# A change to a kernel

A Trainium2 kernel in raw Bass. Each change is traced through the code before it is run; then its result is given, and at the end why.

## The inputs

From the reference program:

~~~python
D_MODEL = 1024
BATCH = 1
SEQ = 256
DEPTH = 2
MEM_TOKENS = 256
HEAD_DIM = 64
MIX_WIDTH = D_MODEL
MEM_HEADS = 4
MEM_WIDTH = MEM_HEADS * HEAD_DIM
MAIN_WIDTH = MIX_WIDTH - MEM_WIDTH
S5_GROUP_DIM = 16
S5_GROUPS = MAIN_WIDTH // S5_GROUP_DIM
S5_STATE = 64
S5_DT_MIN = 0.001
S5_DT_MAX = 0.1
MOBA_HEADS = MAIN_WIDTH // HEAD_DIM
MOBA_KV_HEADS = 4
MOBA_GROUP = MOBA_HEADS // MOBA_KV_HEADS
KV_WIDTH = MOBA_KV_HEADS * HEAD_DIM
MOBA_BLOCK = 256
MOBA_TOP_BLOCKS = 3
MOBA_Q_CHUNK = 16
D_FF_DENSE = 256 * ((8 * D_MODEL // 3 + 255) // 256)
N_EXPERTS = 8
TOP_K = 2
D_FF_EXPERT = 7 * D_MODEL // 2
N_A_LAYERS = DEPTH // 2
RMS_EPS = 1e-6
NEG_INF = -1e30
kernel_name = "yoco_s5_moba_mem_moe_trunk"
~~~

The reference program's inputs, by name, type and shape:

~~~text
x: float32 [1, 256, 1024]
mem: float32 [1, 256, 1024]
l0_mix_norm: float32 [1024]
l0_w_in: float32 [1024, 1024]
l0_s5_lam_re: float32 [48, 64]
l0_s5_lam_im: float32 [48, 64]
l0_s5_log_dt: float32 [48]
l0_s5_b_re: float32 [48, 64, 16]
l0_s5_b_im: float32 [48, 64, 16]
l0_s5_c_re: float32 [48, 16, 64]
l0_s5_c_im: float32 [48, 16, 64]
l0_s5_d: float32 [768]
l0_s5_w_glu: float32 [768, 768]
l0_s5_b_glu: float32 [768]
l0_mem_norm: float32 [1024]
l0_w_mem_k: float32 [1024, 256]
l0_w_mem_v: float32 [1024, 256]
l0_mem_q_gain: float32 [64]
l0_mem_k_gain: float32 [64]
l0_w_out: float32 [1024, 1024]
l0_ffn_norm: float32 [1024]
l0_ffn_w_gate: float32 [1024, 2816]
l0_ffn_w_up: float32 [1024, 2816]
l0_ffn_w_down: float32 [2816, 1024]
kv_norm: float32 [1024]
kv_w_k: float32 [1024, 256]
kv_w_v: float32 [1024, 256]
kv_k_gain: float32 [64]
l1_mix_norm: float32 [1024]
l1_w_in: float32 [1024, 1024]
l1_moba_q_gain: float32 [64]
l1_mem_norm: float32 [1024]
l1_w_mem_k: float32 [1024, 256]
l1_w_mem_v: float32 [1024, 256]
l1_mem_q_gain: float32 [64]
l1_mem_k_gain: float32 [64]
l1_w_out: float32 [1024, 1024]
l1_ffn_norm: float32 [1024]
l1_moe_router: float32 [1024, 8]
l1_moe_w_gate: float32 [8, 1024, 3584]
l1_moe_w_up: float32 [8, 1024, 3584]
l1_moe_w_down: float32 [8, 3584, 1024]
~~~

## The kernel

This version passes the check below. Parts that the changes do not touch are left out, as marked.

~~~python
import math
import numpy as np
import concourse.bass as bass
from concourse import mybir
from contextlib import ExitStack
P = 128
T = 256
TM = T // P
D = 1024
KT = D // P
HD = 64
GROUPS, GDIM, NSTATE = 48, 16, 64
# ... lines 13 to 15 left out
CHUNKS = T // STEPS
NE, FFE = 8, 3584
# ... lines 18 to 26 left out
NFP = 3
HALF = SLOT // 2
NH = 6
G_MIX0, G_MEM0, G_FFN0, G_KV, G_MIX1, G_MEM1, G_FFN1, G_BGLU = (8 * n for n in range(8))
G_ROWS = 8 * 7 + 6
def trunk(nc, w, out):
    fp, f32r, i32 = mybir.dt.float32, mybir.dt.float32r, mybir.dt.int32
    ALU, ACT, AX = mybir.AluOpType, mybir.ActivationFunctionType, mybir.AxisListType
    ctx = ExitStack()
    with ctx:
        ctx.enter_context(nc.allow_non_contiguous_dma(reason="short head gain vectors"))
        sems = {}
        def S(name):
            if name not in sems:
                sems[name] = ctx.enter_context(nc.semaphore(name))
            return sems[name]
# ... lines 43 to 46 left out
        def at(off, *shape, rows=P, row0=0):
            n = int(np.prod(shape))
            assert off >= RING_END or off + n <= RING_END
            v = ring[row0:row0 + rows, off:off + n] if off < RING_END else work[row0:row0 + rows, off - RING_END:off - RING_END + n]
            if len(shape) == 2:
                v = v.rearrange("p (a b) -> p a b", a=shape[0])
            if len(shape) == 3:
                v = v.rearrange("p (a b c) -> p a b c", a=shape[0], b=shape[1])
            return v
# ... lines 56 to 64 left out
        XS = at(28672, TM, D)
        HS0 = 30720
        HS = at(HS0, TM, D)
        HT0 = 32768
        HT = at(HT0, KT, T)
        CT0 = 34816
        CT = at(CT0, KT, T)
        A0, B0, C0 = 36864, 43008, 49152
# ... lines 73 to 77 left out
        ident = take_c(P)
        iota = take_c(CAP)
        gT = take_c(G_ROWS)
# ... lines 81 to 84 left out
        ss = take_c(4)
        rs = take_c(4)
# ... lines 87 to 92 left out
        ROUT = take_c(KT, NE)
# ... lines 94 to 104 left out
        VX = at(CT0, 2, PAIRS, CHUNKS)
# ... lines 106 to 113 left out
        Xbd = at(B0 + 3072, 2, PAIRS, 64)
# ... lines 115 to 119 left out
        Dbc = misc(PAIRS, GDIM, rows=32)
        mask16 = misc(GDIM, rows=32)
        grow = misc(P, rows=G_ROWS)
        tr = cut(18432, 24576)
        lam_r, lam_i, ldt, edt = tr(P, rows=PAIRS), tr(P, rows=PAIRS), tr(2, rows=PAIRS), tr(2, rows=PAIRS)
        zr, zi, er, kk, rr, sn, cs = (tr(P, rows=PAIRS) for _ in range(7))
        fr, fi, t0, t1, t2 = (tr(P, rows=PAIRS) for _ in range(5))
        pw = tr(2, 8, P, rows=PAIRS)
        cm = tr(2, 8, P, rows=PAIRS)
        u0 = at(8192 + 3000, 4 * P, rows=PAIRS)
        u1 = at(8192 + 3000 + 512, 4 * P, rows=PAIRS)
        assert 3000 + 1024 <= SLOT
        MEMR = at(CT0, TM, D)
        MT = [at(12288, KT, T), at(14336, KT, T)]
        MKR = [at(8192 + 3000, TM, 256), at(C0 + 4 * T, TM, 256)]
        sqk = at(KX + 1536, 512)
        PB0, PT0, QT0 = at(HS0, 4, 2 * T), at(A0, 4, 2 * T), at(KX, 4, T, rows=HD)
        SIG = at(A0 + 4608, 2, T)
        def hi_lo(name, off, *shape):
            return nc.alloc_sbuf_tensor_at(name, [P, *shape], f32r, offset=BASE + 4 * off)
# ... lines 140 to 145 stand in the diff
        HID0 = at(B0 + 5120, 4, T)
        PT1, KVR, VKV, kTkv = at(A0, 4, 2 * T), at(A0 + 2048, TM, 256), at(A0 + 2560, TM, 256), at(A0 + 3072, 4, T)
        TRI, ONES = at(A0 + 4096, P), at(A0 + 4224, P)
        MSK = at(A0 + 5120, P)
        IDB, MSKB = (nc.alloc_sbuf_tensor_at(n_, [P, P], mybir.dt.bfloat16, offset=BASE + 4 * (A0 + o_))
                     for n_, o_ in (("ident_b", 5248), ("mask_b", 5312)))
        QT1, PB1 = at(B0, 8, T), at(B0 + 4096, 4, 2 * T)
        sq1 = at(B0 + 2048, D)
        HI = hi_lo("w_hi", HT0, NH, HALF)
        LO = [hi_lo(f"w_lo{n}", n * SLOT, SLOT) for n in range(NSLOT)]
        XG = hi_lo("xg_hl", C0, 2, KT, CAP)
        AT0 = hi_lo("at0_hl", C0 + 2 * KT * CAP, 2, 4, CAP)
        mo0 = HT0 + NH * HALF
        mo = cut(mo0, B0 + 6144)
        PICK, SG1 = mo(TM, CAP), mo(512)
        mo(2 * D + T)
        HID = SG1
        YRHL = hi_lo("yr_hl", mo0 + TM * CAP + 512, 2, D)
        PICKTR = hi_lo("pick_t", mo0 + TM * CAP + 512 + 2 * D, T)
        AT1 = hi_lo("at1_hl", mo0 + 3072, 2, 4, CAP)
        LG, SEL, RNK, EX, POS0 = (mo(TM, NE) for _ in range(5))
        CMP, CMP2, LOWER = mo(NE, NE), mo(NE, NE), mo(NE, NE)
# ... lines 168 to 191 left out
        FCH = [512] * 5 + [256]
# ... lines 193 to 247 left out
        def unit(pe, key, b, turn=None):
            n = uses[b]
            uses[b] += 1
            units[key] = (b, n)
            if turn is not None:
                pe.wait_ge(bank_free[b], turn.value(n, PER[b]))
            elif n:
                pe.wait_ge(bank_free[b], n)
            return PS[b]
        def ready(ins, key):
            ins.then_inc(bank_full[units[key][0]], 1)
        def got(eng, key, turn=None):
            b, n = units[key]
            eng.wait_ge(bank_full[b], n + 1 if turn is None else turn.value(n + 1, PER[b]))
            return PS[b]
        def free(ins, key):
            ins.then_inc(bank_free[units[key][0]], 1)
        def read_out(eng, key, turn=None):
            b, n = units[key]
            eng.wait_ge(bank_free[b], n + 1 if turn is None else turn.value(n + 1, PER[b]))
# ... lines 268 to 275 left out
        def part_free(eng, n, turn, key):
            if n in ends_bank:
                kind, c = ends_bank[n]
# ... lines 279 to 317 left out
        def _(pe):
            mm = nc.tensor.matmul
# ... lines 320 to 332 left out
            def wide(name, tag, h, ms, banks, xs, stage, ahead=None):
                if ms[0] == 0:
                    item(name)
                ws = weight_halves(name)
                ps = [unit(pe, (tag, h, m), b) for m, b in zip(ms, banks)]
                for k in range(KT):
                    if ahead:
                        ahead(k)
                    if ms[0] == 0 and k % 2 == 0:
                        pe.wait_ge(S(stage + "_lo"), 4 * h + k // 2 + 1)
                    for m, p in zip(ms, ps):
                        last = three(p[:, :], [x[:, k, m * P:(m + 1) * P] for x in xs],
                                     [w_[:, k * 512:(k + 1) * 512] for w_ in ws], k == 0, k == KT - 1)
                        if k == KT - 1:
                            ready(last, (tag, h, m))
                item_done[name] = item_done[name + "_hi"] = units[(tag, h, ms[-1])]
            def transpose(o, i, rows=P):
                return nc.tensor.transpose(o, i, ident[0:rows, 0:rows])
            def idle_products(b, n):
                pe.wait_ge(bank_free[b], uses[b])
                for _ in range(n):
                    mm(PS[b][:, 0:P], lhsT=ident, rhs=ident, start=True, stop=True)
            pe.wait_ge(S("ident"), 1)
# ... lines 356 to 374 left out
            def proj_half(name, src, tag, h, banks, cols=None, between=None):
                s = item(name)
                for m in range(TM):
                    p = unit(pe, (tag, h, m), banks[2 * h + m])
                    for k in range(KT):
# ... lines 380 to 383 left out
                        last = mm(p[:, :], lhsT=src[:, k, m * P:(m + 1) * P], rhs=s[:, k * 512:(k + 1) * 512],
                                  start=(k == 0), stop=(k == KT - 1))
                    ready(last, (tag, h, m))
                item_done[name] = units[(tag, h, TM - 1)]
            def proj_rows(names, src, tag, banks):
                for h, name in enumerate(names):
                    proj_half(name, src, tag, h, banks)
            idle_products(5, 12)
            proj_half("win0a", HT, "win0", 0, (0, 1, 2, 3), "xT0")
            for m in range(TM):
                pe.wait_ge(S(f"ld_mem{m}"), 16)
            for q in range(4):
                p = unit(pe, ("memT", q), 2 + q)
# ... lines 397 to 399 left out
                ready(last, ("memT", q))
            proj_half("win0b", HT, "win0", 1, (0, 1, 2, 3), None, {0: (6, cm, "cm"), 5: (7, pw, "pw")})
            pe.wait_ge(S("ld_c"), 64)
            for ri in range(2):
                p = unit(pe, ("cT", ri), 4 + ri)
# ... lines 405 to 416 stand in the diff
                    ready(last, (tag, m))
                item_done[name] = units[(tag, TM - 1)]
            for q in range(4):
                read_out(pe, ("memT", q))
            proj_kv("memkv0", MT[0], "mkv0", (4, 5))
            pe.wait_ge(S("u5_act"), STEPS // 2)
            pe.wait_ge(S("u5_dve"), STEPS // 2)
            for n in range(12):
                if n % 4 == 0:
                    p = unit(pe, ("Ug", n // 4), n // 4)
                    for a in range(16):
                        g = n * 4 + a
                        last = nc.tensor.transpose(p[:, a * CHUNKS:(a + 1) * CHUNKS], U5[:, g], ident[CHUNKS:2 * CHUNKS, CHUNKS:2 * CHUNKS])
                    ready(last, ("Ug", n // 4))
# ... lines 431 to 433 left out
                p = unit(pe, ("Bm", n), 4 + n % 2)
                for a in range(4):
                    last = transpose(p[:, a * P:(a + 1) * P], Wt[:, ri, jq * 4 + a])
                ready(last, ("Bm", n))
            for n in range(3):
                read_out(pe, ("Ug", n))
            vb = [unit(pe, ("V", n), n) for n in range(3)]
# ... lines 441 to 484 left out
            def attention(tag, heads, masked, pbuf, pt_sb, banks):
                LB, PB = banks
                ng = len(heads) // 2
                def logits(n):
                    ps = [unit(pe, (tag, "L", n, a), LB[2 * (n % 2) + a]) for a in range(2)]
                    for m in range(TM):
                        for a in range(2):
                            if masked(2 * n + a):
                                o = m * T + m * P
                                mm(ps[a][:, o:o + P], lhsT=IDB[:, :], rhs=MSKB[:, :], start=(m == 0), stop=False,
                                   skip_group_check=True)
# ... lines 496 to 515 left out
                def outs(n):
# ... lines 517 to 519 left out
                    for kt_ in range(TM):
                        for a in range(2):
                            m0 = P if kt_ and masked(2 * n + a) else 0
# ... lines 523 to 555 left out
            for n in range(6):
                s, n0, wn = (sa, n * P, 512) if n < 4 else (sb_, (n - 4) * P, 256)
                p = unit(pe, ("glu", n), 4 + n % 4)
                for k in range(6):
                    last = mm(p[:, 0:T], lhsT=s[:, k * wn + n0:k * wn + n0 + P], rhs=GT6[:, k], start=(k == 0), stop=(k == 5))
                ready(last, ("glu", n))
# ... lines 562 to 570 left out
            def state_space_and_memory(k):
                if k == 3:
                    ou(0)
                    fl(1)
                if k == 6:
                    ou(1)
                if k < 6:
# ... lines 578 to 605 stand in the diff
                if kind == "g" and j == 0:
                    hp = [unit(pe, ("h", c, f), f) for f in range(nf)]
                if kind == "d" and j == 0:
# ... lines 609 to 620 stand in the diff
                                ready(last, ("ffn", 2 * b + m))
                else:
# ... lines 623 to 628 stand in the diff
                                         [HTHL[:, x, k] for x in range(2)], h == 0 and k == 0, k == KT - 1,
                                         skip_group_check=True)
                            if h == 1 and k == KT - 1:
# ... lines 632 to 641 stand in the diff
                wide("win1a", "win1", 0, (m,), (m,), (HTHL[:, 0], HTLO1), "win1")
            pe.wait_ge(S("kv_rows"), 1)
            p = unit(pe, "kvT", 6)
            for i in range(2):
                for m in range(TM):
                    last = transpose(p[:, i * T + m * P:i * T + (m + 1) * P], KVR[:, m, i * P:(i + 1) * P])
            ready(last, "kvT")
            def win1b(m):
                wide("win1b", "win1", 1, (m,), (4 + m,), (HTHL[:, 0], HTLO1), "win1")
            def q_pairs(h, banks):
                for m in range(TM):
                    read_out(pe, ("win1", h, m))
                for b in range(2):
                    p = unit(pe, ("q1T", 2 * h + b), banks[b])
                    for i in range(2):
                        for m in range(TM):
                            c = (4 * h + 2 * b + i) * P
                            last = transpose(p[:, i * T + m * P:i * T + (m + 1) * P], HS[:, m, c:c + P])
                    ready(last, ("q1T", 2 * h + b))
            lg, fl, ou, ng = attention("a1", A1_HEADS, lambda h: h < 12, PB1, PT1, ((0, 1, 2, 3), (6, 7, 4, 5)))
# ... lines 662 to 672 left out
            for n in range(ng):
# ... lines 674 to 676 left out
                        read_out(pe, ("q1T", b))
                if n + 2 < ng:
                    lg(n + 2)
                if n == 0:
                    q_pairs(1, (4, 5))
# ... lines 682 to 700 stand in the diff
            pe.wait_ge(S("tri"), 3)
            p = unit(pe, "place", 5)
            for col, terms in ((0, ((TRI, 0),)), (1, ((ONES, 0), (TRI, 1))), (2, ((ONES, 0), (ONES, 1)))):
                for q, (mat, m) in enumerate(terms):
                    last = mm(p[:, col * NE:(col + 1) * NE], lhsT=mat, rhs=SEL[:, m],
                              start=(q == 0), stop=(q == len(terms) - 1), skip_group_check=True)
            ready(last, "place")
            y_base = [0, 0]
            def gather(turn, key):
                for b in range(2):
                    p = unit(pe, (key, "xg", b), 7 - b, turn)
                    for kk_ in range(4):
                        k = 4 * b + kk_
                        for m in range(TM):
                            last = mm(p[:, kk_ * CAP:(kk_ + 1) * CAP], lhsT=HS[:, m, k * P:(k + 1) * P],
                                      rhs=PICK[:, m], start=(kk_ == 0 and m == 0), stop=(m == TM - 1),
                                      skip_group_check=True)
                    ready(last, (key, "xg", b))
            def scatter(turn, key, bt, n, m):
                if n == 0 and m == 0:
                    for b in range(2):
                        pe.wait_ge(bank_free[4 + b], uses[4 + b] if bt is None else bt.value(y_base[b], 1))
                p = unit(pe, (key, "sc", n, m), 6 + m if bt is None else 7, bt)
                for x in range(2):
                    last = mm(p[:, :], lhsT=PICKTR[0:CAP, m * P:(m + 1) * P], rhs=YRHL[0:CAP, x, n * 512:(n + 1) * 512],
                              start=(x == 0), stop=(x == 1))
                ready(last, (key, "sc", n, m))
            def expert(turn, key):
# ... lines 729 to 739 left out
                for n in range(NPT):
# ... lines 741 to 774 left out
                    if n == GT_AT:
# ... lines 776 to 779 left out
                        for m in range(TM):
                            last = mm(p2[0:CAP, T:T + 1], lhsT=PICK[:, m], rhs=GWC[:, m], start=(m == 0), stop=(m == TM - 1),
                                      skip_group_check=True)
# ... lines 783 to 808 left out
        def _(sp):
# ... lines 810 to 813 left out
            def load_static(n):
                for dst, src in stream[n][1]:
                    sp.dma_start(dst(at(slot_of(n) * SLOT, SLOT)), src).then_inc(full[slot_of(n)], 16)
            for m in range(TM):
                sp.dma_start(XS[:, m], w["x"][0, m * P:(m + 1) * P, :]).then_inc(S(f"ld_x{m}"), 16)
            def load(dst, src, sem):
                sp.dma_start(dst, src).then_inc(S(sem), 16)
            for n in range(NA):
# ... lines 822 to 857 left out
                if NAMES[n] == "memkv1":
# ... lines 859 to 861 left out
                    for s in range(STEPS):
                        for m in range(TM):
                            sp.dma_start(U4[m * 16:(m + 1) * 16, s], HS[s:P:STEPS, m, 0:MAIN]).then_inc(S(f"u_step{s}"), 16)
            def load_expert(e, q):
                kind, c = items[q]
                slot = at(e_slot(q) * SLOT, SLOT)
                if kind == "d":
                    src = w["l1_moe_w_down"][bass.ds(e, 1), c * 512:(c + 1) * 512, :].rearrange("e (k p) n -> p (e k) n", p=P)
                    sp.dma_start(slot.rearrange("p (k n) -> p k n", n=D), src).then_inc(full[e_slot(q)], 16)
                else:
                    src = w["l1_moe_w_gate" if kind == "g" else "l1_moe_w_up"][bass.ds(e, 1), :, c * 512:(c + 1) * 512] \
                        .rearrange("e (k p) n -> p (e k) n", p=P)
                    sp.dma_start(slot.rearrange("p (k n) -> p k n", n=512), src).then_inc(full[e_slot(q)], 16)
# ... lines 875 to 895 left out
            for n, m in SC_AT.values():
                read_out(sp, (("main", "end"), "sc", n, m))
                sp.dma_start(out[0, m * P:(m + 1) * P, n * 512:(n + 1) * 512],
                             XS[:, m, n * 512:(n + 1) * 512]).then_inc(S("stored"), 16)
            with sp.If(over > 0):
# ... lines 901 to 903 left out
                sp.dma_start(out[0].rearrange("(m p) n -> p m n", p=P), XS).then_inc(S("stored_over"), 16)
# ... lines 905 to 907 left out
        def _(pool):
# ... lines 909 to 918 left out
            g.memset(mh, -0.5).then_inc(S("ident"), 1)
            pool.wait_ge(S("ident"), 1)
            def root(tag, n, src, dst, width):
                pool.wait_ge(S("ss_" + tag), n)
                link(g.tensor_scalar(src, src, 1.0 / width, EPS, ALU.mult, ALU.add))
                g.tensor_tensor(dst, src, mh[:, 0:src.shape[-1]], ALU.pow).then_inc(S("rs_" + tag), 1)
# ... lines 925 to 930 left out
            def complex_sums(dst, tag, n0, ops):
                for n in range(PAIRS // 2):
                    pool.wait_ge(S("prods"), 4 * (n0 + n + 1))
                    b = (n0 + n) % 2
                    for ri in range(2):
                        last = g.tensor_tensor(dst[:, ri, 2 * n:2 * n + 2], prod[:, b, 2 * ri].rearrange("p (j c) -> p j c", j=2),
# ... lines 937 to 939 left out
            complex_sums(Wt, "w", 0, (ALU.subtract, ALU.add))
# ... lines 941 to 946 left out
            complex_sums(CA, "ca", 12, (ALU.add, ALU.subtract))
# ... lines 948 to 952 left out
            g.memset(Tm, 0.0).then_inc(S("tm_zero"), 1)
            for jq in range(6):
                read_out(pool, ("K", jq))
            g.tensor_tensor(Kst[:, 0], Kst[:, 0], MD, ALU.add).then_inc(S("kst_d"), 1)
            root("mk1", 1, hss[:, 8:16], hrs[:, 8:16], HD)
# ... lines 958 to 970 stand in the diff
            link(g.memset(TRI, 1.0))
            g.memset(ONES, 1.0).then_inc(S("tri"), 1)
            link(g.memset(MSK, 0.0))
            g.affine_select(out=TRI, in_=TRI, compare_op=ALU.is_gt, fill=0.0, base=0,
                            pattern=[[1, P]], channel_multiplier=-1).then_inc(S("tri"), 1)
# ... lines 976 to 978 left out
            g.tensor_copy(IDB[:, :], ident).then_inc(S("mask_b"), 1)
            g.tensor_copy(MSKB[:, :], MSK).then_inc(S("mask_b"), 1)
            def out_weights(name, c0, n):
                hi_, lo_, x = weight_part(name, c0, n)
                link(g.tensor_copy(hi_, x))
                return g.tensor_tensor(lo_, x, hi_.bitcast(fp), ALU.subtract)
# ... lines 985 to 987 left out
            root("kvh", 1, hss[:, 0:8], hrs[:, 0:8], HD)
            for c in range(2, 4):
                out_weights("wout1a", c * PART, PART).then_inc(S("wout1_lo"), 1)
            root("q1a", 2, hss[:, 8:24], hrs[:, 8:24], HD)
# ... lines 992 to 998 stand in the diff
            root("f1", 2, ss[:, 0:2], rs[:, 0:2], D)
        @block.scalar
        def _(act):
            ac = nc.scalar.activation
            def load(dst, src, sem):
                act.dma_start(dst, src).then_inc(S(sem), 16)
# ... lines 1005 to 1007 left out
            for r, name in ((G_MIX0, "l0_mix_norm"), (G_MEM0, "l0_mem_norm"), (G_FFN0, "l0_ffn_norm"), (G_KV, "kv_norm"),
                            (G_MIX1, "l1_mix_norm"), (G_MEM1, "l1_mem_norm"), (G_FFN1, "l1_ffn_norm")):
                load(grow[r:r + 8, :], w[name].rearrange("(r p) -> r p", p=P), "ld_gains")
            load(grow[G_BGLU:G_BGLU + 6, :], w["l0_s5_b_glu"].rearrange("(r p) -> r p", p=P), "ld_gains")
            def square(src, tag, col, ld=None):
                for m in range(TM):
                    if ld:
                        act.wait_ge(S(f"{ld}{m}"), 16)
                    ac((at(12288, TM, D) if src is MEMR else HS)[:, m], src[:, m], ACT.Square,
                       accum_out=ss[:, col + m:col + m + 1]).then_inc(S("ss_" + tag), 1)
            def scale_rows(src, tag, col, done):
                act.wait_ge(S("rs_" + tag), 1)
                for m in range(TM):
                    ac(HS[:, m], src[:, m], ACT.Copy, scale=rs[:, col + m:col + m + 1]).then_inc(S(done), 1)
            square(XS, "x0", 2, "ld_x")
# ... lines 1023 to 1033 left out
            def gains_out(key, q, outs):
                p = got(act, (key, q))
                for dst, row in outs:
                    for a in range(2):
                        k = 2 * q + a
                        last = ac(dst[:, k], p[:, a * T:(a + 1) * T], ACT.Copy, scale=gT[:, row + k:row + k + 1])
                free(last, (key, q))
# ... lines 1041 to 1072 left out
            for n in range(3):
                p = got(act, ("V", n))
                dst, src = (VX[:, n, 0:16], p[:, :].rearrange("p (j c) -> p j c", c=CHUNKS)) if n < 2 else \
# ... lines 1076 to 1081 left out
            def mem_keys_out(l):
                for m in range(TM):
                    got(act, ("mkT", l, m))
                for m in range(TM):
                    p = got(act, ("mkT", l, m))
                    if l:
                        cp = ac(kT1[:, :, m * P:(m + 1) * P], p[:, 0:2 * P].rearrange("p (h t) -> p h t", h=2), ACT.Copy,
                                scale=gp[:, 1:2])
                    else:
                        cp = ac(kT0[:, :, m * P:(m + 1) * P], p[0:HD, :].rearrange("p (h t) -> p h t", h=4), ACT.Copy,
                                scale=gp[0:HD, 0:1])
                    free(cp, ("mkT", l, m))
# ... lines 1094 to 1136 left out
            for n in range(6):
# ... lines 1138 to 1144 left out
                if n in (3, 4):
                    for c in range(2 * (n - 3), 2 * (n - 3) + 2):
                        weights_hi("wout0a", "wout0", c)
            for n in range(2):
                pt_out("m0", n, PT0, lambda h: False)
            for c in range(4):
                weights_hi("wout0b", "wout0", c)
            def cols_out(tag, outs):
                for q in (1, 3):
                    gains_out("T" + tag, q, outs)
            def norm(tag, col, parts, rows=True):
                for key in parts:
                    read_out(act, key)
                square(XS, tag, col)
                if tag == "f0":
                    mem_keys_out(1)
                if rows:
                    scale_rows(XS, tag, col, "rows_" + tag)
            def f_hi(n):
                kind, c, j = fparts[n]
                it = NAMES.index(f"{kind}{c}")
                if j == 0:
                    act.wait_ge(full[slot_of(it)], need[it])
                if n >= NFP:
                    f_free(act, n - NFP)
                ac(FPART[:, n % NFP, 0], at(slot_of(it) * SLOT + j * PART, PART), ACT.Copy).then_inc(S("f_hi"), 1)
            act.wait_ge(S("ct0"), 6)
            for n in range(2):
# ... lines 1173 to 1208 stand in the diff
                    last = ac(HTHL[:, 0, k], p[:, a * T:(a + 1) * T], ACT.Copy, scale=gT[:, G_MIX1 + k:G_MIX1 + k + 1])
                last.then_inc(S("ht1_hi"), 1)
            for c in range(4):
                weights_hi("win1a", "win1", c)
            act.wait_ge(S("rs_kv"), 1)
            kv_out("kv", 2, lambda m: KVR[:, m], lambda m: VKV[:, m])
            for c in range(4):
                weights_hi("win1b", "win1", c)
            def win1_out(h, m):
                p = got(act, ("win1", h, m))
                free(ac(HS[:, m, h * 512:(h + 1) * 512], p[:, :], ACT.Copy, scale=rs[:, 2 + m:3 + m]), ("win1", h, m))
            def q_pairs_out(b):
                p = got(act, ("q1T", b))
                free(ac(QT1[:, 2 * b:2 * b + 2], p[:, :].rearrange("p (h t) -> p h t", h=2), ACT.Copy), ("q1T", b))
# ... lines 1223 to 1228 left out
            free(cp, "kvT")
# ... lines 1230 to 1232 left out
            for n in range(2):
                softmax("a1", n, PB1, lambda h: h < 12, A1_HEADS)
            win1_out(1, 1)
            for n in range(ng):
                pt_out("a1", n, PT1, lambda h: h < 12)
                if n == 0:
# ... lines 1239 to 1246 stand in the diff
                if j == 0:
                    act.wait_ge(full[e_slot(q)], q_turn.weights(e_need(q)))
                ac(w_hi(n), at(e_slot(q) * SLOT + j * HALF, HALF), ACT.Copy).then_inc(S("hi"), 1)
            for n in range(3):
                hi(n, Turn(0, 0))
            act.wait_ge(S("rt_d"), 1)
            ac(EX, LG, ACT.Exp).then_inc(S("rt_e"), 1)
            def xg_out(turn, key):
                for b in range(2):
                    p = got(act, (key, "xg", b), turn)
                    for a in range(4):
                        k = 4 * b + a
                        last = ac(XG[:, 0, k], p[:, a * CAP:(a + 1) * CAP], ACT.Copy, scale=gT[:, G_FFN1 + k:G_FFN1 + k + 1])
                    last.then_inc(S("hi_small"), 1)
            def expert(turn, key):
                later = Turn(turn.i + 1, turn.start)
                for s in range(NPT):
# ... lines 1264 to 1267 left out
                    if k < NPT and k % 2 == 1 and items[k // 2][0] == "g":
                        c = items[k // 2][1]
                        p = got(act, (key, "gu", c, 0), turn)
                        free(ac(SG1[0:CAP], p[0:CAP, :], ACT.Silu), (key, "gu", c, 0))
# ... lines 1272 to 1300 left out
        def _(dve):
# ... lines 1302 to 1308 left out
            tt, tsc = v.tensor_tensor, v.tensor_scalar
# ... lines 1310 to 1331 left out
            tsc(t0, rr, -1.0, None, ALU.mult).then_inc(S("ang"), 1)
            dve.wait_ge(S("ang"), 1)
            link(tt(t0, t0, rr, ALU.max))
            tsc(kk, t0, -1.0, math.pi / 2, ALU.mult, ALU.add).then_inc(S("ang"), 1)
# ... lines 1336 to 1369 left out
            tsc(t0[0:1, 0:1], t0[0:1, 0:1], 1.0, None, ALU.mult).then_inc(S("s5_cm"), 1)
            tsc(t1[0:1, 0:1], t1[0:1, 0:1], 1.0, None, ALU.mult).then_inc(S("s5_pw"), 1)
# ... lines 1372 to 1388 left out
            def head_norm(rows, nh, tag, c0, sq, done):
# ... lines 1390 to 1395 left out
                v.tensor_reduce(out=hss[:, c0:c0 + nh], in_=sqv[:, 0:nh], axis=AX.X, op=ALU.add).then_inc(S("ss_" + tag), 1)
# ... lines 1397 to 1429 left out
            for n, (a, b) in enumerate(((hg[:, 0:1], hg[:, 1:2]), (hg[:, 2:3], hg[:, 3:4]), (hg[:, 4:5], hgk))):
                tsc(gp[:, n:n + 1], a, b, SCALE, ALU.mult, ALU.mult).then_inc(S("gp"), 1)
# ... lines 1432 to 1469 left out
            def weights_lo(name, stage, h, c):
                dve.wait_ge(S(stage + "_hi"), 4 * h + c + 1)
                hi_, lo_, x = weight_part(name, c * PART, PART)
                tt(lo_, x, hi_.bitcast(fp), ALU.subtract).then_inc(S(stage + "_lo"), 1)
# ... lines 1474 to 1484 left out
            for n in range(6):
# ... lines 1486 to 1492 left out
                tt(CT[:, n], SIG[:, n % 2], GT6[:, n], ALU.mult).then_inc(S("ct0"), 1)
                if n in (3, 4):
                    for c in range(2 * (n - 3), 2 * (n - 3) + 2):
                        weights_lo("wout0a", "wout0", 0, c)
            o_out("m0", 0, M0_HEADS)
            o_out("m0", 1, M0_HEADS)
            for c in range(4):
                weights_lo("wout0b", "wout0", 1, c)
            def residual(keys):
                for h, m, key in keys:
                    p = got(dve, key)
                    x = XS[:, m, h * 512:(h + 1) * 512]
                    free(tt(x, x, p[:, :], ALU.add), key)
            def cols_out(tag, outs):
                for q in (0, 2):
                    p = got(dve, ("T" + tag, q))
                    for dst, row in outs:
                        for a in range(2):
                            k = 2 * q + a
                            last = tsc(dst[:, k], p[:, a * T:(a + 1) * T], gT[:, row + k:row + k + 1], None, ALU.mult)
                    free(last, ("T" + tag, q))
            def f_lo(n):
                kind, c, j = fparts[n]
                it = NAMES.index(f"{kind}{c}")
                dve.wait_ge(S("f_hi"), n + 1)
                tt(FPART[:, n % NFP, 1], at(slot_of(it) * SLOT + j * PART, PART), FPART[:, n % NFP, 0].bitcast(fp),
# ... lines 1519 to 1526 stand in the diff
                    k = 2 * q + a
                    last = v.scalar_tensor_tensor(HTHL[:, 1, k], p[:, a * T:(a + 1) * T], gT[:, G_FFN0 + k:G_FFN0 + k + 1],
                                                  HTHL[:, 0, k].bitcast(fp), ALU.mult, ALU.subtract)
                free(last, ("Tf0", q))
            n_sg = 0
# ... lines 1532 to 1542 stand in the diff
                if n - NFP in f_bank and fparts[n - NFP][0] == "u":
                    c = fparts[n - NFP][1]
                    nf = FCH[c] // P
# ... lines 1546 to 1559 stand in the diff
                    last = v.scalar_tensor_tensor(HTLO1[:, k], p[:, a * T:(a + 1) * T], gT[:, G_MIX1 + k:G_MIX1 + k + 1],
                                                  HTHL[:, 0, k].bitcast(fp), ALU.mult, ALU.subtract)
                free(last, ("Tkv", q))
            for c in range(4):
                weights_lo("win1a", "win1", 0, c)
            for m in range(TM):
                read_out(dve, ("kv", m))
# ... lines 1567 to 1569 left out
            def q_squares(h, m, tag):
                read_out(dve, ("win1", h, m))
                head_norm([(heads_of(HS[:, m, h * 512:(h + 1) * 512]), 8)], 8, tag, 8 + 16 * h + 8 * m,
                          sq1[:, m * 512:(m + 1) * 512], None)
            def q_pairs_out(b):
                p = got(dve, ("q1T", b))
                free(v.tensor_copy(QT1[:, 2 * b:2 * b + 2], p[:, :].rearrange("p (h t) -> p h t", h=2)), ("q1T", b))
# ... lines 1577 to 1586 left out
            for n in range(2):
                maxima("a1", n, ca, A1_HEADS)
            for n in range(2):
                normalise("a1", n, PB1, ca)
            for n in range(ng):
                if n == 2:
                    dve.wait_ge(S("rs_q1b"), 1)
                if n + 2 < ng:
                    maxima("a1", n + 2, ca, A1_HEADS)
                if n >= 1:
                    o_out("a1", n - 1, A1_HEADS)
# ... lines 1598 to 1600 left out
                if n + 2 < ng:
                    normalise("a1", n + 2, PB1, ca)
            o_out("a1", ng - 1, A1_HEADS)
            got(dve, ("a1", "O", ng - 1))
            zeros(YRHL.rearrange("p x n -> p (x n)"), 2 * D)
            zeros(PICKTR, T)
            link(v.memset(LOWER, 0.0))
            for e in range(1, NE):
# ... lines 1609 to 1615 stand in the diff
                tt(LO[e_slot(q)][:, j * HALF:(j + 1) * HALF], at(e_slot(q) * SLOT + j * HALF, HALF), w_hi(n).bitcast(fp),
                   ALU.subtract).then_inc(S("lo"), 1)
            for n in range(2):
                lo(Turn(0, 0), n)
            p = got(dve, "router")
            dve.wait_ge(S("rs_f1"), 1)
            for m in range(TM):
                last = tsc(LG[:, m], p[:, m * NE:(m + 1) * NE], rs[:, m:m + 1], None, ALU.mult)
            free(last, "router")
            read_out(dve, "router")
            for m in range(TM):
                me = LG[:, m].unsqueeze(2).to_broadcast([P, NE, NE])
                ot = LG[:, m].unsqueeze(1).to_broadcast([P, NE, NE])
# ... lines 1629 to 1631 left out
                link(tt(CMP, CMP, CMP2, ALU.add))
                link(v.tensor_reduce(out=RNK[:, m], in_=CMP, axis=AX.X, op=ALU.add))
            tsc(SEL, RNK, 1.5, None, ALU.is_lt).then_inc(S("sel"), 1)
            link(v.tensor_reduce(out=vt[:, 0:2], in_=LG, axis=AX.X, op=ALU.max))
            tt(LG, LG, vt[:, 0:2].unsqueeze(2).to_broadcast([P, TM, NE]), ALU.subtract).then_inc(S("rt_d"), 1)
            dve.wait_ge(S("rt_e"), 1)
            link(tt(EX, EX, SEL, ALU.mult))
            link(v.tensor_reduce(out=vt[:, 2:4], in_=EX, axis=AX.X, op=ALU.add))
# ... lines 1640 to 1652 left out
            tsc(flag, vt[:, 6:7], CAP + 0.5, None, ALU.is_gt).then_inc(S("flag"), 1)
# ... lines 1654 to 1657 left out
            def xg_out(turn, key):
                for b in range(2):
                    dve.wait_ge(S("hi_small"), b + 1 if turn is None else turn.count("hi_small", NC_E + b + 1))
# ... lines 1661 to 1743 left out
~~~

## The check

Each version is built for the chip and then run in the instruction-level simulator with its race detector on. The run must end, and the outputs must be finite and agree with the reference within bounds. A version can fail by a data race, a semaphore race, a deadlock, NaN or inf, wrong values, a read of memory that it has not written, or a refusal by the build. The simulator fills memory that was never written with NaN and refuses most reads of bytes that still belong to an earlier tile. The race detector takes semaphore waits and drains, with what follows from them, as order. Queue order serves between TensorE's matmuls and transposes, except in the row-tile case below; on another engine it does not order a compute instruction's write after an earlier compute instruction's read, whatever the distance. It also counts as data races, when nothing orders them, two engines on one PSUM bank and 32-partition quadrant, reads included; two matmuls from different row tiles of one tiling mode into one bank and quadrant; and two Pool instructions in which different Q7 cores both read or both write the same 16 partitions, the cores being counted from each operand's start partition. A wait on an engine's compute instruction covers its earlier compute instructions. Most reads of SBUF or PSUM bytes last written under another tensor's name are refused, padding included.

## Change 1, to the kernel above

~~~diff
--- before.py
+++ after.py
@@ -140,6 +140,10 @@
         HTHL = hi_lo("ht_hl", HT0, 2, KT, T)
         CTH0 = hi_lo("ct_hi", B0, KT, T)
         HTLO1 = hi_lo("ht_lo", A0, KT, T)
+        CTL0 = hi_lo("ct_lo", B0 + 2048, KT, T)
+        ONESF, DG, RSB = at(HS0, P), at(HS0 + P, TM, P), at(HS0 + 3 * P, T)
+        JUNK0 = at(B0 + 4096, TM, D)
+        HTF = at(B0, KT, T)
         FPART = hi_lo("fpart_hl", A0, NFP, 2, PART)
         HIDHL = hi_lo("hid_hl", B0, 2, 2, 4, T)
         SG0 = at(B0 + 4096, 4, T)
@@ -405,12 +409,14 @@
                 for a in range(3):
                     last = transpose(p[:, a * P:(a + 1) * P], cnat[:, ri, a])
                 ready(last, ("cT", ri))
-            def proj_kv(name, src, tag, banks):
+            def proj_kv(name, src, tag, banks, ahead=None):
                 s = item(name)
                 for m in range(TM):
                     p = unit(pe, (tag, m), banks[m])
                     for h in range(2):
                         for k in range(KT):
+                            if ahead and m == 0 and h == 0:
+                                ahead(k)
                             last = mm(p[:, h * 256:(h + 1) * 256], lhsT=src[:, k, m * P:(m + 1) * P],
                                       rhs=s[:, h * 2048 + k * 256:h * 2048 + (k + 1) * 256],
                                       start=(k == 0 and h == 0), stop=(k == KT - 1), skip_group_check=True)
@@ -578,28 +584,19 @@
                     pe.wait_ge(S("ct0_lo"), k + 1)
                 else:
                     pe.wait_ge(S("m0_ct"), k - 5)
-            wide("wout0a", "wout0", 0, (0, 1), (0, 1), (CTH0, HTHL[:, 1]), "wout0", state_space_and_memory)
-            for m in range(TM):
-                wide("wout0b", "wout0", 1, (m,), (2 + m,), (CTH0, HTHL[:, 1]), "wout0")
+            def flip_cols(tag, q, b, parts):
+                p = unit(pe, ("T" + tag, q), b)
+                for m in range(TM):
+                    read_out(pe, parts[m])
+                    for k in (2 * q, 2 * q + 1):
+                        last = transpose(p[:, (k % 2) * T + m * P:(k % 2) * T + (m + 1) * P], XS[:, m, k * P:(k + 1) * P])
+                ready(last, ("T" + tag, q))
+            wide("wout0a", "wout0", 0, (0, 1), (0, 1), (CTH0, CTL0), "wout0", state_space_and_memory)
             mem_keys(1, (6, 7))
-            def rows_to_cols(tag, src=None, parts=()):
-                if src is None:
-                    src = HS
-                    pe.wait_ge(S("rows_" + tag), TM)
-                for key in parts:
-                    read_out(pe, key)
-                for q in range(4):
-                    p = unit(pe, ("T" + tag, q), q)
-                    for k in (2 * q, 2 * q + 1):
-                        for m in range(TM):
-                            last = transpose(p[:, (k % 2) * T + m * P:(k % 2) * T + (m + 1) * P],
-                                             src[:, m, k * P:(k + 1) * P])
-                    ready(last, ("T" + tag, q))
-            idle_products(5, 24)
-            rows_to_cols("f0")
-            idle_products(5, 7)
-            for q in range(4):
-                read_out(pe, ("Tf0", q))
+            wide("wout0b", "wout0", 1, (0,), (4,), (CTH0, CTL0), "wout0")
+            for q in range(2):
+                flip_cols("f0", q, 6 + q, [("wout0", 0, m) for m in range(TM)])
+            wide("wout0b", "wout0", 1, (1,), (5,), (CTH0, CTL0), "wout0")
             st[0] += len(f_last)
             for n, (kind, c, j) in enumerate(fparts):
                 nf = FCH[c] // P
@@ -609,12 +606,23 @@
                     pe.wait_ge(S("hid_lo"), c + 1)
                     if c == 0:
                         acc = [unit(pe, ("ffn", b), 4 + b) for b in range(4)]
+                if n == 1:
+                    for q in range(2, 4):
+                        flip_cols("f0", q, 4 + q, [("wout0", 1, m) for m in range(TM)])
+                if n == 4:
+                    pe.wait_ge(S("ones_f"), 1)
+                    pe.wait_ge(S("dg"), 1)
+                    p = unit(pe, "rsb", 6)
+                    for m in range(TM):
+                        last = mm(p[:, m * P:(m + 1) * P], lhsT=ONESF, rhs=DG[:, m], start=(m == 0), stop=True, skip_group_check=True)
+                    ready(last, "rsb")
                 pe.wait_ge(S("f_lo"), n + 1)
                 hl = FPART[:, n % NFP, 0], FPART[:, n % NFP, 1]
                 if kind == "d":
-                    for m in range(TM):
-                        for b in range(2):
-                            end = c == len(FCH) - 1 and j == nf - 1
+                    end = c == len(FCH) - 1 and j == nf - 1
+                    for x0 in range(2):
+                        for x1 in range(2):
+                            m, b = (x1, x0) if end else (x0, x1)
                             last = three(acc[2 * b + m][:, :], [HIDHL[:, c % 2, x, j, m * P:(m + 1) * P] for x in range(2)],
                                          [w_[:, b * 512:(b + 1) * 512] for w_ in hl], c == 0 and j == 0, end)
                             if end:
@@ -623,6 +631,8 @@
                     h, kpp = "gu".index(kind), PART // FCH[c]
                     for kk_ in range(kpp):
                         k = j * kpp + kk_
+                        if c == 0 and kind == "g" and k % 2 == 0:
+                            read_out(pe, ("Tf0", k // 2))
                         for f in range(nf):
                             o = kk_ * FCH[c] + f * P
                             last = three(hp[f][:, h * T:(h + 1) * T], [w_[:, o:o + P] for w_ in hl],
@@ -632,10 +642,9 @@
                                 ready(last, ("h", c, f))
                 if n not in f_bank:
                     last.then_inc(S("f_used"), 1)
-            rows_to_cols("kv", XS, [("ffn", b) for b in range(4)])
-            pe.wait_ge(S("ct_kv_act"), 2)
-            pe.wait_ge(S("ct_kv_dve"), 2)
-            proj_kv("kv", CT, "kv", (4, 5))
+            for q in range(4):
+                flip_cols("kv", q, q, [("ffn", q // 2 * 2 + m) for m in range(TM)])
+            proj_kv("kv", CT, "kv", (4, 5), lambda k: pe.wait_ge(S("ct_kv_act" if k < 4 else "ct_kv_dve"), k % 4 // 2 + 1))
             for q in range(4):
                 read_out(pe, ("Tkv", q))
             for m in range(TM):
@@ -682,19 +691,20 @@
                 ou(n)
             wide("wout1a", "wout1", 0, (0, 1), (0, 1), (HTHL[:, 0], HTHL[:, 1]), "wout1",
                  lambda k: pe.wait_ge(S("a1_ct"), k + 1))
-            for m in range(TM):
-                wide("wout1b", "wout1", 1, (m,), (2 + m,), (HTHL[:, 0], HTHL[:, 1]), "wout1")
-            idle_products(7, 6)
-            rows_to_cols("f1", XS, [("wout1", h, m) for h in range(2) for m in range(TM)])
-            idle_products(7, 7)
+            wide("wout1b", "wout1", 1, (0,), (2,), (HTHL[:, 0], HTHL[:, 1]), "wout1")
+            for q in range(2):
+                flip_cols("f1", q, 6 + q, [("wout1", 0, m) for m in range(TM)])
+            wide("wout1b", "wout1", 1, (1,), (3,), (HTHL[:, 0], HTHL[:, 1]), "wout1")
+            for q in range(2, 4):
+                flip_cols("f1", q, q - 2, [("wout1", 1, m) for m in range(TM)])
+            pe.wait_ge(S("ld_router"), 16)
+            p = unit(pe, "router", 4)
             for q in range(4):
                 read_out(pe, ("Tf1", q))
-            pe.wait_ge(S("ld_router"), 16)
-            p = unit(pe, "router", 4)
-            for m in range(TM):
-                for k in range(KT):
-                    last = mm(p[:, m * NE:(m + 1) * NE], lhsT=HT[:, k, m * P:(m + 1) * P], rhs=ROUT[:, k],
-                              start=(k == 0), stop=(k == KT - 1), skip_group_check=True)
+                for m in range(TM):
+                    for k in (2 * q, 2 * q + 1):
+                        last = mm(p[:, m * NE:(m + 1) * NE], lhsT=HTF[:, k, m * P:(m + 1) * P], rhs=ROUT[:, k],
+                                  start=(k == 0 and m == 0), stop=(k == KT - 1), skip_group_check=True)
             ready(last, "router")
             idle_products(7, 25)
             pe.wait_ge(S("sel"), 1)
@@ -958,13 +968,14 @@
             for n in range(6):
                 pool.wait_ge(S("ct0"), n + 1)
                 link(g.tensor_copy(CTH0[:, n], CT[:, n]))
-                g.tensor_tensor(HTHL[:, 1, n], CT[:, n], CTH0[:, n].bitcast(fp), ALU.subtract).then_inc(S("ct0_lo"), 1)
-            def o_halves(tag, n, dst, k):
+                g.tensor_tensor(CTL0[:, n], CT[:, n], CTH0[:, n].bitcast(fp), ALU.subtract).then_inc(S("ct0_lo"), 1)
+            def o_halves(tag, n, dst, k, low):
                 read_out(pool, (tag, "O", n))
                 link(g.tensor_copy(dst[:, k], CT[:, k]))
-                g.tensor_tensor(HTHL[:, 1, k], CT[:, k], dst[:, k].bitcast(fp), ALU.subtract).then_inc(S(tag + "_ct"), 1)
+                g.tensor_tensor(low[:, k], CT[:, k], dst[:, k].bitcast(fp), ALU.subtract).then_inc(S(tag + "_ct"), 1)
             for n in range(2):
-                o_halves("m0", n, CTH0, 6 + n)
+                o_halves("m0", n, CTH0, 6 + n, CTL0)
+            g.memset(ONESF, 1.0).then_inc(S("ones_f"), 1)
             root("f0", 2, ss[:, 0:2], rs[:, 0:2], D)
             root("kv", 2, ss[:, 2:4], rs[:, 2:4], D)
             got(pool, ("ffn", 3))
@@ -992,7 +1003,7 @@
             root("q1b", 2, hss[:, 24:40], hrs[:, 24:40], HD)
             weights_there(pool, "wout1b")
             for n in range(8):
-                o_halves("a1", n, HTHL[:, 0], n)
+                o_halves("a1", n, HTHL[:, 0], n, HTHL[:, 1])
                 last = out_weights("wout1b", n * PART // 2, PART // 2)
                 if n % 2 == 1:
                     last.then_inc(S("wout1_lo"), 1)
@@ -1173,36 +1184,43 @@
                 got(act, ("m0", "O", n))
             for n in range(NFP):
                 f_hi(n)
-            norm("f0", 0, [("wout0", h, m) for h in range(2) for m in range(TM)])
+            mem_keys_out(1)
             for q in range(4):
                 p = got(act, ("Tf0", q))
                 for a in range(2):
                     k = 2 * q + a
                     last = ac(HTHL[:, 0, k], p[:, a * T:(a + 1) * T], ACT.Copy, scale=gT[:, G_FFN0 + k:G_FFN0 + k + 1])
                 last.then_inc(S("ht_hi"), 1)
+            for h in range(2):
+                for m in range(TM):
+                    read_out(act, ("wout0", h, m))
+            for m in range(TM):
+                ac(JUNK0[:, m], XS[:, m], ACT.Square, accum_out=ss[:, m:m + 1]).then_inc(S("ss_f0"), 1)
+            n_gs = 0
             for n in range(NFP, len(fparts) + NFP):
                 if n < len(fparts):
                     f_hi(n)
                 kind, c, j = fparts[n - NFP + 1] if n - NFP + 1 < len(fparts) else ("", 0, 0)
                 if n - NFP + 1 in f_bank and kind == "u":
                     for f in range(FCH[c] // P):
-                        p = got(act, ("h", c, f))
-                        ac(SG0[:, f], p[:, 0:T], ACT.Silu).then_inc(S("sg0"), 1)
+                        n_gs += 1
+                        act.wait_ge(S("gs"), n_gs)
+                        ac(SG0[:, f], SG0[:, f], ACT.Silu).then_inc(S("sg0"), 1)
                 if n - NFP in f_bank and fparts[n - NFP][0] == "u":
                     c = fparts[n - NFP][1]
                     nf = FCH[c] // P
                     for f in range(nf):
                         read_out(act, ("h", c, f))
                     ac(HIDHL[:, c % 2, 0, 0:nf], HID0[:, 0:nf], ACT.Copy).then_inc(S("hid_hi"), 1)
-            norm("kv", 2, [("ffn", b) for b in range(4)], rows=False)
-            for q in (1, 3):
+            for q in range(2):
                 p = got(act, ("Tkv", q))
                 for a in range(2):
                     last = ac(CT[:, 2 * q + a], p[:, a * T:(a + 1) * T], ACT.Copy, scale=gT[:, G_KV + 2 * q + a:G_KV + 2 * q + a + 1])
                 last.then_inc(S("ct_kv_act"), 1)
-            for q in (1, 3, 0, 2):
-                if q % 2 == 0:
-                    act.wait_ge(S("ct_kv_dve"), q // 2 + 1)
+            norm("kv", 2, [("ffn", b) for b in range(4)], rows=False)
+            for q in range(4):
+                if q >= 2:
+                    act.wait_ge(S("ct_kv_dve"), q - 1)
                 p = got(act, ("Tkv", q))
                 for a in range(2):
                     k = 2 * q + a
@@ -1239,8 +1257,11 @@
                     q_pairs_out(3)
                 if n + 2 < ng:
                     softmax("a1", n + 2, PB1, lambda h: h < 12, A1_HEADS)
-            norm("f1", 0, [("wout1", h, m) for h in range(2) for m in range(TM)], rows=False)
-            cols_out("f1", [(HT, G_FFN1)])
+            for q in range(2):
+                gains_out("Tf1", q, [(HTF, G_FFN1)])
+            for m in range(TM):
+                read_out(act, ("wout1", 1, m))
+                ac(HS[:, m], XS[:, m], ACT.Square, accum_out=ss[:, m:m + 1]).then_inc(S("ss_f1"), 1)
             scale_rows(XS, "f1", 0, "rows_f1")
             def hi(n, q_turn):
                 q, j = n // 2, n % 2
@@ -1519,8 +1540,10 @@
                    ALU.subtract).then_inc(S("f_lo"), 1)
             for n in range(NFP):
                 f_lo(n)
-            residual([(h, m, ("wout0", h, m)) for h in range(2) for m in range(TM)])
+            residual([(h, m, ("wout0", h, m)) for h, m in ((0, 0), (0, 1), (1, 0))])
             for q in range(4):
+                if q == 2:
+                    residual([(1, 1, ("wout0", 1, 1))])
                 dve.wait_ge(S("ht_hi"), q + 1)
                 p = PS[units[("Tf0", q)][0]]
                 for a in range(2):
@@ -1532,11 +1555,26 @@
             for n in range(NFP, len(fparts) + NFP):
                 if n < len(fparts):
                     f_lo(n)
+                if n == NFP + 1:
+                    dve.wait_ge(S("rs_f0"), 1)
+                    for m in range(TM):
+                        last = tsc(DG[:, m], ident, rs[:, m:m + 1], None, ALU.mult)
+                    last.then_inc(S("dg"), 1)
+                if n == NFP + 3:
+                    p = got(dve, "rsb")
+                    free(v.tensor_copy(RSB, p[:, 0:T]), "rsb")
+                    read_out(dve, "rsb")
                 if n - NFP + 1 in f_bank and n - NFP + 1 < len(fparts) and fparts[n - NFP + 1][0] == "u":
                     c = fparts[n - NFP + 1][1]
                     if c:
                         dve.wait_ge(S("hid_lo"), c)
+                    def gate(f):
+                        p = got(dve, ("h", c, f))
+                        tt(SG0[:, f], p[:, 0:T], RSB, ALU.mult).then_inc(S("gs"), 1)
+                    gate(0)
                     for f in range(FCH[c] // P):
+                        if f + 1 < FCH[c] // P:
+                            gate(f + 1)
                         n_sg += 1
                         dve.wait_ge(S("sg0"), n_sg)
                         free(tt(HID0[:, f], SG0[:, f], PS[units[("h", c, f)][0]][:, T:2 * T], ALU.mult), ("h", c, f))
@@ -1546,14 +1584,18 @@
                     dve.wait_ge(S("hid_hi"), c + 1)
                     tt(HIDHL[:, c % 2, 1, 0:nf], HID0[:, 0:nf], HIDHL[:, c % 2, 0, 0:nf].bitcast(fp),
                        ALU.subtract).then_inc(S("hid_lo"), 1)
-            residual([(h, m, ("ffn", 2 * h + m)) for h in range(2) for m in range(TM)])
-            for q in (0, 2):
+            for h in range(2):
+                for m in range(TM):
+                    p = got(dve, ("ffn", 2 * h + m))
+                    x = XS[:, m, h * 512:(h + 1) * 512]
+                    free(v.scalar_tensor_tensor(x, p[:, :], rs[:, m:m + 1], x, ALU.mult, ALU.add), ("ffn", 2 * h + m))
+            for q in (2, 3):
                 p = got(dve, ("Tkv", q))
                 for a in range(2):
                     last = tsc(CT[:, 2 * q + a], p[:, a * T:(a + 1) * T], gT[:, G_KV + 2 * q + a:G_KV + 2 * q + a + 1], None, ALU.mult)
                 last.then_inc(S("ct_kv_dve"), 1)
-            for i, q in enumerate((1, 3, 0, 2)):
-                dve.wait_ge(S("ht1_hi"), i + 1)
+            for q in range(4):
+                dve.wait_ge(S("ht1_hi"), q + 1)
                 p = PS[units[("Tkv", q)][0]]
                 for a in range(2):
                     k = 2 * q + a
@@ -1609,7 +1651,12 @@
                 last = v.memset(LOWER[:, e, 0:e], 1.0)
             link(last)
             residual([(h, m, ("wout1", h, m)) for h in range(2) for m in range(TM)])
-            cols_out("f1", [(HT, G_FFN1)])
+            for q in range(2, 4):
+                p = got(dve, ("Tf1", q))
+                for a in range(2):
+                    k = 2 * q + a
+                    last = tsc(HTF[:, k], p[:, a * T:(a + 1) * T], gT[:, G_FFN1 + k:G_FFN1 + k + 1], None, ALU.mult)
+                free(last, ("Tf1", q))
             def lo(turn, n):
                 q, j = n // 2, n % 2
                 dve.wait_ge(S("hi"), turn.count("hi", n + 1))
~~~

### Trace

Step 1. Hunks in the diff's order.
- Names: CTL0 (B0+2048, 2048 words), ONESF/DG/RSB (HS0, 640 words), JUNK0 (B0+4096, 2048), HTF (B0, 2048).
- PE proj_kv: gains `ahead`.
- PE wout0: low half is CTL0, wout0b on banks 4 and 5, mem_keys(1) moved earlier, `flip_cols` replaces rows_to_cols, idle products removed.
- PE FFN: flips 2 and 3 at n=1, "rsb" on bank 6 at n=4, last down part reordered, per-k waits on Tf0.
- PE kv: flips on banks 0..3, waits inside the projection.
- PE wout1/router: flips on 6, 7, 0, 1; router reads HTF with one start.
- Pool: lows to CTL0, memset ONESF, `low` argument.
- ACT: mem_keys_out(1) first, squares to JUNK0, silu in place in SG0, CT for q 0,1, HTF for q 0,1.
- DVE: split residual, DG, RSB, gate, residual scaled by rs, CT for q 2,3, HTF for q 2,3.

Step 2. CTL0. HT0=32768, CT0=34816, A0=36864, B0=43008. HTHL[:,1] is exactly CT, so lows formerly overwrote CT. Now Pool reads CT and writes B0+2048..4095. Is CT still being read when DVE writes HTHL[:,1,k]? DVE waits `ht_hi`, ACT waits Tf0, and PE issues that flip after wout0a, whose k=7 waits `m0_ct` at 7-5=2. Pool is finished by then. Xbd starts at B0+3072; its PE readers precede glu, and Pool waits ct0, which follows glu. The placement of GT6, and perhaps of others at B0+2048, is in left-out lines, so it stays undecided there.

Step 3. Can wout0 deadlock? PE: wout0a, mkT on 6,7, wout0b m0 on 4, then flip 0 waits the readers of wout0,0,0 and 0,1. DVE does f_lo(0..2), then (0,0),(0,1),(1,0), all produced already. f_hi(0..2) needs only g0 loaded. ACT then empties mkT, which frees banks 6,7 for flips 0,1. DVE handles Tf0 0 and 1, then (1,1), produced on bank 5 after the flips. At n=0 PE needs Tf0,0; at n=1 it flips 2,3 after (1,1) and after Tf0,0/1 are freed. ACT then reads them, and n=2 (k=4,5) waits Tf0,2. The cycle is open throughout. The moved mem_keys_out(1) writes kT1, whose address is left out.

Step 4. Are the flips reading XS that DVE is writing? Flips 0,1 take columns 0..511 after h=0 rows; DVE meanwhile writes columns 512..1023. Disjoint bytes. Each flip bank is read by ACT, then by DVE only after ht_hi q+1, so no PSUM conflict arises.

Step 5. rs path. ACT squares wait all four wout0 readers, giving ss_f0=2; Pool's root gives rs_f0. DVE iteration n=4 does f_lo(4), which needs part 1 consumed, then DG. PE n=4 waits dg. DVE reads rsb at n=6, where f_lo(6) needs part 3, consumed before PE's n=4. The first gate is at n-3+1=7, so n=9, after RSB. No cycle. Bank 6 is freed before acc takes it at the first down part.

Step 6. rsb flags: m=0 starts, m=1 does not. The first clears the bank's bits, so columns 128..255 are overwritten, as the Trainium skill's PSUM page states. The sum over partitions of ident*rs yields rs[j] in every row, the right broadcast.

Step 7. HS0 bytes held PB0. Pool's memset follows read_out of both m0 O units, behind PE's reads of PB0; DVE's DG write is later still. The kv squares overwrite RSB only after read_out of ffn, which DVE frees after its gates.

Step 8. JUNK0 overlaps SG0 and HID0. DVE's first gate follows RSB, hence rs_f0, hence the squares. For c≥1, does a gate write SG0 after DVE's own unordered read? `dve.wait_ge(S("hid_lo"), c)` waits on an instruction after those reads. ACT's silu waits gs 1,2,...; DVE issues gate(f+1) then waits sg0 f+1. RSB's own write is covered by `read_out(dve, "rsb")`. Each DVE operation has one PSUM tensor input, a legal form.

Step 9. Arithmetic. HTHL lacks rs; the gate is rs*g before silu, the up factor is raw, and the residual does p*rs[:,m]+x. That equals silu(rs g)*(rs u) times the down weights. RMS scaling is restored exactly once per factor. The final down part has b outer, m inner, so acc 0,1,2,3 become ready in DVE's order, and ffn 3 stays last for Pool's `got`.

Step 10. kv. Flips q=0,1 wait ffn 0,1 (columns 0..511); q=2,3 wait ffn 2,3. ACT writes CT 0..3, DVE 4..7. Waits: k=0 act 1, k=2 act 2, k=4 dve 1, k=6 dve 2, all matching. ACT reads bank 2 after ct_kv_dve 1, bank 3 after 2; DVE returns after ht1_hi q+1. The overwritten HTHL and FPART were last read by PE before these flips.

Step 11. HTF against HI. NH*HALF=12288, so HI spans 32768..45055 and its sixth half is exactly B0..B0+2047, HTF. Could hi(0..2) write it before the router reads? w_hi is left out. In the passing kernel the router read HT (half 0) while these three writes were unordered with it, and "place" reads TRI/ONES (half 4), which Pool wrote before them. Three consecutive halves avoiding 0 and 4 are 1,2,3, which leaves half 5 alone; this is inference. Later writes follow ACT's `rt_d`, behind DVE's `got(dve, "router")`. QT1's readers are behind the flips. YRHL and PICK lie at B0+2048 and above.

Step 12. Router flags. With interleaved m, a second start at m=1,k=0 would be harmful: it would clear the bits of m=0. The line has `start=(k == 0 and m == 0)`, so m=1's first product overwrites and the rest add. Each q waits read_out of Tf1,q. The f1 square of row m waits wout1,1,m, which covers DVE's earlier h=0 update.

Step 13. The removed idle products carried only free-bank waits, and `unit` waits for itself. Removed rows_f0 has no printed waiter left.

Step 14. No fault appears in printed lines. The riskiest access is HTF in the sixth w_hi half, closed for later halves by the rt_d wait and for the first three by inference; next come CTL0's and kT1's unseen neighbours. The forecast is a pass.

Verdict before the run: it passes the check (chance of passing: 77 in 100).

### Result

The version passed the check.

## Why change 1 passed

A near version failed with a data race:

~~~text
RaceCondition: Single-core race (core 0)
WRITE(work_50) without proper synchronization with prior op READ(ht_hl_51) which is PE instruction #2500, but this WRITE is only synchronized with PE instructions through #2495.
Prior Instruction I-3013 :  PE Matmult wait:S[bank_free3]>=15 out=[dt.float32@bank3_set:[[512, 128], [1, 512]]] in=[dt.float32r@w_lo4_64_set:[[4096, 128], [1, 512]], dt.float32r@ht_hl_51_set+128:[[4096, 128], [1, 128]]] start_tensor_calc=True stop_tensor_calc=False tile_size=(128, 128) tile_position=(0, 0) 
[cut]
~~~

From that version to this one:

~~~diff
--- before.py
+++ after.py
@@ -144,4 +144,5 @@
         ONESF, DG, RSB = at(HS0, P), at(HS0 + P, TM, P), at(HS0 + 3 * P, T)
         JUNK0 = at(B0 + 4096, TM, D)
+        HTF = at(B0, KT, T)
         FPART = hi_lo("fpart_hl", A0, NFP, 2, PART)
         HIDHL = hi_lo("hid_hl", B0, 2, 2, 4, T)
@@ -703,5 +704,5 @@
                 for m in range(TM):
                     for k in (2 * q, 2 * q + 1):
-                        last = mm(p[:, m * NE:(m + 1) * NE], lhsT=HT[:, k, m * P:(m + 1) * P], rhs=ROUT[:, k],
+                        last = mm(p[:, m * NE:(m + 1) * NE], lhsT=HTF[:, k, m * P:(m + 1) * P], rhs=ROUT[:, k],
                                   start=(k == 0 and m == 0), stop=(k == KT - 1), skip_group_check=True)
             ready(last, "router")
@@ -1258,5 +1259,5 @@
                     softmax("a1", n + 2, PB1, lambda h: h < 12, A1_HEADS)
             for q in range(2):
-                gains_out("Tf1", q, [(HT, G_FFN1)])
+                gains_out("Tf1", q, [(HTF, G_FFN1)])
             for m in range(TM):
                 read_out(act, ("wout1", 1, m))
@@ -1655,5 +1656,5 @@
                 for a in range(2):
                     k = 2 * q + a
-                    last = tsc(HT[:, k], p[:, a * T:(a + 1) * T], gT[:, G_FFN1 + k:G_FFN1 + k + 1], None, ALU.mult)
+                    last = tsc(HTF[:, k], p[:, a * T:(a + 1) * T], gT[:, G_FFN1 + k:G_FFN1 + k + 1], None, ALU.mult)
                 free(last, ("Tf1", q))
             def lo(turn, n):
~~~

The narrowest place is the second output projection. PE now issues flips `("Tf1", 0)` and `("Tf1", 1)` between `wout1b` for m=0 and m=1. ACT can therefore scale column tiles while the m=1 products still read `(HTHL[:, 0], HTHL[:, 1])`. HTHL[:, 0] lies at HT0, the same bytes as HT. `HTF = at(B0, KT, T)` keeps the result right, because the drain goes to B0..B0+2047 instead: ACT writes the first 1024 words, for flips 0 and 1, and DVE writes the rest.

The near version had `gains_out("Tf1", q, [(HT, G_FFN1)])`. Its message names a WRITE of work_50 against PE's READ of ht_hl_51, in a matmul on bank3 with lhsT columns from 128: `wout1b`, m=1, its first product. The write was synchronized only through PE #2495, and the read is #2500. The four transposes of flip 1 fit between them, so the write is likely that of flip 0.

B0's earlier tenant, QT1, also covers 2048 words. Its readers are logits products, issued before the flips, and ACT's `got` on a flip covers them. The router reads the same new name.

The deciding rule is from the check's statement, and the Trainium skill agrees that engines are ordered only by semaphores: a wait on a PE compute instruction covers earlier compute ones, never later ones.

On a chip. No chip run of this version is shown, and a pass in the simulator leaves that open.

The trace in hindsight. The forecast was right. Step 14 named HTF as the riskiest access, but Step 11, which examined it, weighed only its new place: the `w_hi` halves, QT1, YRHL and PICK. No step asked why HT could not serve: `wout1b` m=1 still reads HTHL when ACT drains the first flips. Step 4 tested the early f0 flips only against XS and for PSUM conflicts on their own banks.

Step 11 is false at "QT1's readers are behind the flips": they are issued ahead of them, which is what makes the write safe. Its sum holds: 32768 + 6·2048 = 45056, so the sixth half begins at 43008 = B0.

Step 11's first three halves were inferred, since `w_hi` is left out. Steps 2 and 3 left B0+2048 and kT1 open. The pass settles these doubts for the simulator.

To carry over. When a consumer's input is produced before the last matmul of the preceding stage, check that the drain's destination does not share bytes with that matmul's operands. The semaphore on the earlier PE result does not cover products issued later.
